# Moving the in-place f-block sums and differences of the down projection from VectorE to GpSimd, with the accumulating weight DMAs reordered into the same Pool loop

A Trainium2 kernel in raw Bass, reviewed for correctness before it was run.

## The reference

~~~python
import math
import jax, jax.numpy as jnp
from jax import lax
import numpy as np
D_MODEL = 1024
BATCH = 1
SEQ = 512
DEPTH = 1
HEAD_DIM = 64
D_MIX = D_MODEL
D_MOBA = D_MIX // 2
D_RET = D_MIX - D_MOBA
N_HEADS_MOBA = D_MOBA // HEAD_DIM
N_HEADS_RET = D_RET // HEAD_DIM
N_PROJ = 3 * D_MOBA + 4 * D_RET
MOBA_BLOCK = 256
MOBA_TOPK = 3
Q_BLOCK = 128
RET_CHUNK = 256
REL_BUCKETS = 32
REL_MAX_DIST = 128
ROPE_BASE = 10000.0
D_FF = ((8 * D_MODEL // 3 + 255) // 256) * 256
CONV_WIDTH = 3
EPS = 1e-6
NEG = -1e30
kernel_name = 'hybrid_moba_retention_block'
def rmsnorm(x, g):
    xf = x.astype(jnp.float32)
    y = xf * lax.rsqrt(jnp.mean(xf * xf, axis=-1, keepdims=True) + EPS)
    return (y * g.astype(jnp.float32)).astype(x.dtype)
def t5_bucket(rel):
    n = jnp.maximum(rel, 0)
    max_exact = REL_BUCKETS // 2
    n_f = jnp.maximum(n, 1).astype(jnp.float32)
    large = max_exact + (jnp.log(n_f / max_exact) / math.log(REL_MAX_DIST / max_exact)
                         * (REL_BUCKETS - max_exact)).astype(jnp.int32)
    large = jnp.minimum(large, REL_BUCKETS - 1)
    return jnp.where(n < max_exact, n, large)
def moba_attention(q, k, v, rel_bias):
    B, H, S, D = q.shape
    nb = S // MOBA_BLOCK
    n_sel = min(MOBA_TOPK, nb)
    scale = D ** -0.5
    kb = k.reshape(B, H, nb, MOBA_BLOCK, D)
    vb = v.reshape(B, H, nb, MOBA_BLOCK, D)
    k_mean = jnp.mean(kb.astype(jnp.float32), axis=3).astype(k.dtype)
    bias_t = rel_bias.T.astype(jnp.float32)
    head_ix = jnp.arange(H)[None, :, None, None, None]
    blk_pos = jnp.arange(MOBA_BLOCK, dtype=jnp.int32)
    gather = jax.vmap(jax.vmap(lambda blocks, ix: blocks[ix]))
    def one_query_block(i):
        q0 = i * Q_BLOCK
        qi = lax.dynamic_slice_in_dim(q, q0, Q_BLOCK, axis=2)
        t = q0 + jnp.arange(Q_BLOCK, dtype=jnp.int32)
        c = q0 // MOBA_BLOCK
        gate = jnp.einsum('bhqd,bhnd->bhqn', qi, k_mean).astype(jnp.float32)
        gate = jnp.where(jnp.arange(nb) < c, gate, -jnp.inf)
        _, idx = lax.top_k(gate, n_sel)
        valid = idx < c
        k_sel = gather(kb, idx)
        v_sel = gather(vb, idx)
        s_sel = jnp.einsum('bhqd,bhqnkd->bhqnk', qi, k_sel).astype(jnp.float32) * scale
        pos_sel = idx[..., None] * MOBA_BLOCK + blk_pos
        bias_sel = bias_t[head_ix, t5_bucket(t[:, None, None] - pos_sel)]
        s_sel = jnp.where(valid[..., None], s_sel + bias_sel, NEG)
        k_own = lax.dynamic_slice_in_dim(k, c * MOBA_BLOCK, MOBA_BLOCK, axis=2)
        v_own = lax.dynamic_slice_in_dim(v, c * MOBA_BLOCK, MOBA_BLOCK, axis=2)
        rel_own = t[:, None] - (c * MOBA_BLOCK + blk_pos)[None, :]
        s_own = jnp.einsum('bhqd,bhkd->bhqk', qi, k_own).astype(jnp.float32) * scale
        bias_own = bias_t[:, t5_bucket(rel_own)]
        s_own = jnp.where(rel_own >= 0, s_own + bias_own, NEG)
        logits = jnp.concatenate(
            [s_sel.reshape(B, H, Q_BLOCK, n_sel * MOBA_BLOCK), s_own], axis=-1)
        p = jax.nn.softmax(logits, axis=-1).astype(v.dtype)
        p_sel = p[..., :n_sel * MOBA_BLOCK].reshape(B, H, Q_BLOCK, n_sel, MOBA_BLOCK)
        p_own = p[..., n_sel * MOBA_BLOCK:]
        return (jnp.einsum('bhqnk,bhqnkd->bhqd', p_sel, v_sel)
                + jnp.einsum('bhqk,bhkd->bhqd', p_own, v_own))
    outs = lax.map(one_query_block, jnp.arange(S // Q_BLOCK, dtype=jnp.int32))
    return outs.transpose(1, 2, 0, 3, 4).reshape(B, H, S, D)
def rotary(x):
    S, D = x.shape[2], x.shape[3]
    inv = ROPE_BASE ** (-jnp.arange(0, D, 2, dtype=jnp.float32) / D)
    ang = jnp.arange(S, dtype=jnp.float32)[:, None] * inv[None, :]
    cos, sin = jnp.cos(ang), jnp.sin(ang)
    x1, x2 = x[..., :D // 2], x[..., D // 2:]
    return jnp.concatenate([x1 * cos - x2 * sin, x1 * sin + x2 * cos], axis=-1)
def retention(q, k, v, g):
    B, H, S, D = q.shape
    C = RET_CHUNK
    NC = S // C
    qf = rotary(q.astype(jnp.float32))
    kf = rotary(k.astype(jnp.float32)) * (D ** -0.5)
    vf = v.astype(jnp.float32)
    log_gamma = jnp.log(1.0 - 2.0 ** (-5.0 - jnp.arange(H, dtype=jnp.float32)))
    n = jnp.arange(C, dtype=jnp.float32)
    rel = n[:, None] - n[None, :]
    decay_mask = jnp.where(rel >= 0, jnp.exp(jnp.maximum(rel, 0.0)[None] * log_gamma[:, None, None]), 0.0)
    qc = qf.reshape(B, H, NC, C, D)
    kc = kf.reshape(B, H, NC, C, D)
    vc = vf.reshape(B, H, NC, C, D)
    scores = jnp.einsum('bhcnd,bhcmd->bhcnm', qc, kc) * decay_mask[None, :, None]
    y_inner = jnp.einsum('bhcnm,bhcme->bhcne', scores, vc)
    decay_end = jnp.exp((C - 1.0 - n)[None, :] * log_gamma[:, None])
    kv = jnp.einsum('bhcmd,bhcme->bhcde', kc * decay_end[None, :, None, :, None], vc)
    chunk_decay = jnp.exp(C * log_gamma)[None, :, None, None]
    def step(state, kv_c):
        return state * chunk_decay + kv_c, state
    _, r_prev = lax.scan(step, jnp.zeros((B, H, D, D), jnp.float32), jnp.moveaxis(kv, 2, 0))
    r_prev = jnp.moveaxis(r_prev, 0, 2)
    decay_start = jnp.exp((n + 1.0)[None, :] * log_gamma[:, None])
    y_cross = jnp.einsum('bhcnd,bhcde->bhcne', qc, r_prev) * decay_start[None, :, None, :, None]
    y = (y_inner + y_cross).reshape(B, H, S, D)
    mu = jnp.mean(y, axis=-1, keepdims=True)
    var = jnp.mean(jnp.square(y - mu), axis=-1, keepdims=True)
    y = (y - mu) * lax.rsqrt(var + EPS)
    y = y.transpose(0, 2, 1, 3).reshape(B, S, H * D)
    return (jax.nn.silu(g.astype(jnp.float32)) * y).astype(q.dtype)
def setup_inputs(seed: int = 0) -> dict:
    key = jax.random.key(seed)
    ks = jax.random.split(key, 12)
    L = DEPTH
    def nrm(k, shape, scale):
        return jax.random.normal(k, shape, jnp.float32) * scale
    return {
        'x': nrm(ks[0], (BATCH, SEQ, D_MODEL), 1.0),
        'norm_mix_pre': 1.0 + nrm(ks[1], (L, D_MODEL), 0.05),
        'w_in': nrm(ks[2], (L, D_MODEL, N_PROJ), D_MODEL ** -0.5),
        'rel_bias': nrm(ks[3], (REL_BUCKETS, N_HEADS_MOBA), 0.5),
        'w_out': nrm(ks[4], (L, D_MIX, D_MODEL), D_MIX ** -0.5),
        'norm_mix_post': 1.0 + nrm(ks[5], (L, D_MODEL), 0.05),
        'norm_ffn_pre': 1.0 + nrm(ks[6], (L, D_MODEL), 0.05),
        'w_up': nrm(ks[7], (L, D_MODEL, 2 * D_FF), D_MODEL ** -0.5),
        'conv_w': nrm(ks[8], (L, CONV_WIDTH, 2 * D_FF), CONV_WIDTH ** -0.5),
        'conv_b': nrm(ks[9], (L, 2 * D_FF), 0.02),
        'w_down': nrm(ks[10], (L, D_FF, D_MODEL), D_FF ** -0.5),
        'norm_ffn_post': 1.0 + nrm(ks[11], (L, D_MODEL), 0.05),
    }
def reference(x, norm_mix_pre, w_in, rel_bias, w_out, norm_mix_post,
              norm_ffn_pre, w_up, conv_w, conv_b, w_down, norm_ffn_post):
    B, S, _ = x.shape
    S_pad = -(-S // MOBA_BLOCK) * MOBA_BLOCK
    def heads(t, n_heads):
        return t.reshape(B, S_pad, n_heads, HEAD_DIM).transpose(0, 2, 1, 3)
    for l in range(DEPTH):
        h = rmsnorm(x, norm_mix_pre[l])
        proj = jnp.einsum('bsd,dn->bsn', h, w_in[l])
        proj = jnp.pad(proj, ((0, 0), (0, S_pad - S), (0, 0)))
        qa, ka, va, qr, kr, vr, gr = jnp.split(
            proj, np.cumsum([D_MOBA, D_MOBA, D_MOBA, D_RET, D_RET, D_RET])[:].tolist(), axis=-1)
        ya = moba_attention(heads(qa, N_HEADS_MOBA), heads(ka, N_HEADS_MOBA),
                            heads(va, N_HEADS_MOBA), rel_bias)
        ya = ya.transpose(0, 2, 1, 3).reshape(B, S_pad, D_MOBA)
        yr = retention(heads(qr, N_HEADS_RET), heads(kr, N_HEADS_RET),
                       heads(vr, N_HEADS_RET), gr)
        y = jnp.concatenate([ya, yr], axis=-1)[:, :S]
        y = jnp.einsum('bsn,nd->bsd', y, w_out[l])
        x = x + rmsnorm(y, norm_mix_post[l])
        h = rmsnorm(x, norm_ffn_pre[l])
        u = jnp.einsum('bsd,df->bsf', h, w_up[l])
        up = jnp.pad(u, ((0, 0), (CONV_WIDTH - 1, 0), (0, 0)))
        u = conv_b[l] + sum(conv_w[l, j] * up[:, j:j + S] for j in range(CONV_WIDTH))
        a, b = jnp.split(u, 2, axis=-1)
        f = jax.nn.gelu(a, approximate=True) * b
        y = jnp.einsum('bsf,fd->bsd', f, w_down[l])
        x = x + rmsnorm(y, norm_ffn_post[l])
    return x
_drawn_inputs = setup_inputs
def setup_inputs(seed=0):
    import zlib
    import numpy as np
    out = dict(_drawn_inputs(seed))
    spreads = {}
    factors = {'conv_b': 3.396}
    for name, (base, spread) in spreads.items():
        noise = np.random.default_rng([zlib.crc32(name.encode()), seed]).standard_normal(out[name].shape)
        drawn = base * np.exp(spread * noise) if base else spread * noise
        out[name] = __import__('jax').numpy.asarray(drawn.astype(out[name].dtype))
    for name, factor in factors.items():
        out[name] = (out[name] * factor).astype(out[name].dtype)
    return out
~~~

## The kernel before

This version passed the check below.

Parts that the change does not touch are left out, as marked.

~~~python
import math
from contextlib import ExitStack
import concourse.bass as bass
import numpy as np
from concourse import mybir
F32 = mybir.dt.float32
F32R = mybir.dt.float32r
ALU = mybir.AluOpType
ACT = mybir.ActivationFunctionType
AX = mybir.AxisListType
P = 128
SEQ, D = 512, 1024
HD = 64
HEADS = 8
DMIX = HEADS * HD
PAIRS = HEADS // 2
DFF = 2816
FT = DFF // P
KT = D // P
ST = SEQ // P
EPS = 1e-6
BUCKETS, MAX_DIST = 32, 128
VEC = SEQ + P
GROUPS = [1, 0, 2, 4, 3, 5, 6]
KA, QA, VA, KR, QR, VR, GR = range(7)
NU = 7
OUT0 = NU * PAIRS
UP0 = OUT0 + 2 * KT
SWEEP = FT // 2
SLOTS = 4
PLAIN = 2
UP_WHEN = {1: 0, 2: 4, 7: 5, 4: 9, 6: 10, 5: 13, 3: 15}
# ... lines 33 to 36 left out
UP_UNITS = [("plain", 0, j) for j in range(4)] + [u for _, u in sorted(_steady, key=lambda e: e[0]) if u not in _tail] + _tail
UP_AT = {u: n for n, u in enumerate(UP_UNITS)}
EARLY_DOWN = 4
PLAIN_DONE = UP_AT["plain", PLAIN - 1, 3] + 1
UP_LOADS = {1: (0, 0), 4: (1, 1), 2: (0, 1)}
UP_ADDS = {7: (1, 0), 6: (1, 1), 3: (0, 1), 5: (1, 0)}
UP_NEXT = {1: 7, 7: 6, 6: 3, 4: 5}
DOWN0 = UP0 + len(UP_UNITS) - EARLY_DOWN
COUPLES = 6
DOWN_UNITS = [(1, 0), (1, 1), (1, 2), (5, 0), (1, 3), (5, 1), (6, 0), (1, 4), (5, 2), (1, 5), (5, 3),
# ... lines 47 to 49 left out
TAIL_UNITS = 3
DOWN_AT = {u: n for n, u in enumerate(DOWN_UNITS)}
CHAINS = {"x": ((1, (0, 0)), (5, (0, 1)), (6, (1, 1)), (4, (1, 0))),
          "y": ((3, (1, 1)), (7, (0, 1))),
          "z": ((2, (1, 0)),)}
STAGE = {p: (c, k) for c, stages in CHAINS.items() for k, (p, _) in enumerate(stages)}
BLOCK = {p: b for stages in CHAINS.values() for p, b in stages}
CHAIN_ORDER = [(STAGE[p][0], g) for p, g in DOWN_UNITS if STAGE[p][1] == 0]
RAWS = 6
F_EARLY = {(2, 5): (0,), (2, 7): (1,), (2, 8): (2,), (2, 9): (3,), (2, 10): (4,), (5, 9): (5,), ("down", 0): (6,),
           (5, 10): (7,), (3, 10): (8,)}
F_DIFF = {(2, 4): 0, (2, 6): 1, (5, 7): 2, (5, 8): 3}
F_SLOTS = 17
# ... lines 63 to 99 left out
def adds_of_slot(n):
    return sum(raw_slot_of(m) == raw_slot_of(n) and is_added(m) for m in range(n + 1))
def before_in_slot(n):
    return max((m for m in range(n) if raw_slot_of(m) == raw_slot_of(n)), default=None)
def freed_at(n):
    return max((m + 1 for m in range(n) if slot_of(m) == slot_of(n)), default=0)
POOL_TO = 1
def lo_count(n):
    if n < POOL_TO:
        return n + 1
# ... lines 110 to 117 left out
def build(nc, x, norm_mix_pre, w_in, rel_bias, w_out, norm_mix_post, norm_ffn_pre, w_up,
          conv_w, conv_b, w_down, norm_ffn_post, rotary, decay, onehot, out):
    ctx = ExitStack()
    with ctx:
        def sb(name, shape, dt=F32):
            return ctx.enter_context(nc.sbuf_tensor(name, shape, dt))
        def sem(name):
            return ctx.enter_context(nc.semaphore(name))
# ... lines 126 to 149 left out
        with ExitStack() as below:
            below.enter_context(nc.sbuf_tensor("rows_below", [P, (FT - 4) * SEQ], F32))
            fy = below.enter_context(nc.sbuf_tensor("fy", [P, 2, SEQ], F32R))
        work = sb("work", [P, 11776])
        with ExitStack() as mixer:
            qsA, ksA, qsR, ksR = [mixer.enter_context(nc.sbuf_tensor(name, [P, 2, SEQ], F32R))
# ... lines 156 to 182 left out
        T_OF = {7: 0, 4: 1, 6: 2, 5: 3}
# ... lines 184 to 200 left out
        def finished(s, half):
            return last_gained[:, s, :] if s < 2 and not half else block_sum(s, half)
        def raw_unit(n):
            c = raw_of(n)
            return (late[:, c - 4, :] if c >= 4 else raw[:, c, :])[:, 0:512 * pairs_of(DOWN_UNITS[n][1])]
# ... lines 206 to 215 left out
        def t_block(p, part_):
# ... lines 217 to 219 left out
            return hT[:, part_, k:k + 4, 256 * right:256 * right + 256]
        def f_block(g, odd, half):
            t, w = 4 * g + odd, slice(half * 256, half * 256 + 256)
            return fT[:, t:t + 2 * pairs_of(g) - 1:2, w]
# ... lines 224 to 229 left out
        banks = ctx.enter_context(nc.psum_tensor("bank", [P, 8, 512], F32))
        bank = [banks[:, b, :] for b in range(8)]
        UNIT_BANK = [0, 1, 0, 1, 0, 1, 7]
        S_BANK, T_BANK, YA_BANK, YR_BANK = (2, 3), (4, 5), 6, 7
        O_BANK = [(0, 1), (5, 6), (2, 3), (4, 7)]
        H_BANK = [(2, 3), (4, 5), (6, 7), (2, 3)] + O_BANK
        UP_BANK = [(0, 1, 5, 6), (2, 3, 4, 7)]
        X_BANK, Y_BANK = [(0, 1), (2, 3), (4, 5)], [6, 7]
# ... lines 238 to 245 left out
        DOWN_BANK = {1: (0, 1), 5: (2, 3), 6: (6, 7), 4: (4, 5), 3: (2, 3), 7: (6, 7), 2: (0, 1)}
# ... lines 247 to 306 left out
        w_down_v = w_down[0].rearrange("(k p) n -> p k n", p=P)
        def up_block(block, i):
            value, half = block
            return w_up_v[:, 4 * half:4 * half + 4, value * DFF + i * (2 * P):value * DFF + (i + 1) * (2 * P)]
        def up_raw(n):
            c = raw_slot_of(n)
            return late[:, c - 4, :] if c >= 4 else raw[:, c, :]
        def w_block(p, g):
            odd, right = BLOCK[p]
            t = 4 * g + odd
            return w_down_v[:, t:t + 2 * pairs_of(g) - 1:2, right * 512:right * 512 + 512]
        bias_dram = nc.dram_tensor("bias_vectors", (HEADS, VEC), F32, kind="Internal")
# ... lines 319 to 327 left out
        def _(sp):
            def load_x(s):
                sp.dma_start(xs[:, s, :], x[0, s * P:(s + 1) * P, :]).then_inc(x_loaded[s], 16)
            def load(n, i, per_turn, source, k_major=True):
                c = slot_of(n)
                if not (isinstance(i, int) and freed_at(n + i * per_turn) == 0):
                    m = n if isinstance(i, int) else n + per_turn
                    last_unit = freed_at(m + (i * per_turn if isinstance(i, int) else 0)) - 1
                    sp.wait_ge(lo_sem(last_unit), at_turn(lambda k: lo_count(freed_at(k) - 1), n, i, per_turn))
                    if not isinstance(i, int):
                        sp.sem_inc(load_granted, 1)
                dst = raw[:, c, :]
                if k_major:
                    dst = dst.rearrange("p (k n) -> p k n", n=source.shape[-1])
                sp.dma_start(dst, source).then_inc(raw_loaded[c], 16)
            def load_turn(i, j0=0, j1=NU):
                for j in range(j0, j1):
# ... lines 345 to 376 left out
            for n in range(UP0 + 4, UP0 + len(UP_UNITS)):
# ... lines 378 to 380 left out
                if before_in_slot(n) is not None:
                    sp.wait_ge(w_lo, lo_count(before_in_slot(n)))
                block = plain_block(*unit[1:]) if unit[0] == "plain" else up_block(UP_LOADS[unit[0]], unit[1])
                sp.dma_start(up_raw(n).rearrange("p (k n) -> p k n", n=block.shape[-1]), block).then_inc(raw_loaded[c], 16)
            for n, (p, g) in enumerate(DOWN_UNITS):
                if STAGE[p][1]:
                    continue
                c = raw_of(n)
                sp.wait_ge(w_lo, lo_count(before_in_slot(down_n(n))))
                sp.dma_start(raw_unit(n), w_block(p, g)).then_inc(raw_loaded[c], 16)
                if (p, g) == (1, COUPLES - 1):
                    sp.wait_ge(vtap0, FT)
                    sp.dma_start(gains[:, 1, :], norm_ffn_post[0].partition_broadcast(P)).then_inc(gains3_loaded, 16)
            for s, half in ((2, 0), (2, 1), (3, 0), (3, 1), (0, 1), (0, 0), (1, 1), (1, 0)):
# ... lines 395 to 399 left out
        def _(pool):
# ... lines 401 to 409 left out
            for low in (klA, klR):
                nc.gpsimd.memset(low.bitcast(F32), 0.0).then_inc(low_cleared, 1)
            def row_rstd(t, src):
                nc.gpsimd.tensor_scalar(meansq[:, t:t + 1], src, 1.0 / D, EPS, ALU.mult, ALU.add).then_inc(ms_done, 1)
                pool.wait_ge(ms_done, t + 1)
                nc.gpsimd.tensor_tensor(rstd[:, t:t + 1], meansq[:, t:t + 1], neghalf[:, 0:1], ALU.pow).then_inc(rstd_done, 1)
            def out_rstd(t):
                pool.wait_ge(o_sq, 2 * t + 2)
                nc.gpsimd.tensor_scalar(meansq[:, 8 + t:9 + t], osum[:, t, 0:1], osum[:, t, 1:2], EPS,
                                        ALU.add, ALU.add).then_inc(o_ms, 1)
                pool.wait_ge(o_ms, t + 1)
                nc.gpsimd.tensor_tensor(rstd[:, 8 + t:9 + t], meansq[:, 8 + t:9 + t], neghalf[:, 0:1],
                                        ALU.pow).then_inc(o_rstd, 1)
            def split_lo(n):
                c = slot_of(n)
                pool.wait_ge(w_hi, n + 1)
                nc.gpsimd.tensor_tensor(ws[:, c, 1, :], raw[:, c, :], ws[:, c, 0, :].bitcast(F32),
                                        ALU.subtract).then_inc(w_lo_pool, 1)
            def x_rstd(s):
                pool.wait_ge(sq_done, s + 1)
# ... lines 430 to 438 left out
            def group_rstd(k):
                pool.wait_ge(r_var, k + 1)
                nc.gpsimd.tensor_scalar(gms[:], gvar[:], 1.0 / HD, EPS, ALU.mult, ALU.add).then_inc(r_ms, 1)
                pool.wait_ge(r_ms, k + 1)
                nc.gpsimd.tensor_tensor(grstd[:], gms[:], neghalf[:], ALU.pow).then_inc(r_rstd, 1)
            def rotary_sum(i, side):
                pool.wait_ge(sin_done, 2 * i + side + 1)
                nc.gpsimd.tensor_tensor(rotc, rotc, rots, ALU.add).then_inc(rotated, 1)
            def double_keys(keys, hi, signal, i):
                pool.wait_ge(hi, 2 * i + 1)
                for h in range(2):
                    own, other = slice(HD * h, HD * h + HD), slice(HD * (1 - h), HD * (1 - h) + HD)
                    nc.gpsimd.tensor_copy(keys[other, h, :], keys[own, h, :]).then_inc(signal, 1)
                    pool.wait_ge(signal, 2 * i + h + 1)
            pool.wait_ge(w_lo_pool, POOL_TO)
            for i in range(PAIRS):
                if i:
                    pool.wait_ge(a_biased, 8 * i)
                pool.dma_start(btab, window(bias_dram, 2 * i, 2)).then_inc(btab_loaded, 16)
                double_keys(ksA, aq_hi, aq_double, i)
                if i:
                    pool.wait_ge(r_decayed, 8 * i)
                pool.dma_start(dtab, window(decay.tensor, 2 * i, 2)).then_inc(dtab_loaded, 16)
                if i:
                    group_rstd(i - 1)
                rotary_sum(i, 0)
                double_keys(ksR, rq_hi, rq_double, i)
                rotary_sum(i, 1)
            group_rstd(PAIRS - 1)
            pool.wait_ge(h_rows, ST)
            pool.wait_ge(vR_turned, PAIRS)
            pool.dma_start(gains[:, 0, :], norm_ffn_pre[0].partition_broadcast(P)).then_inc(gains2_loaded, 16)
            for pair in ((0, 1), (2, 3)):
                for s in pair:
                    out_rstd(s)
                for s in pair:
                    pool.wait_ge(sq_done, ST + s + 1)
                    row_rstd(ST + s, sumsq[:, ST + s:ST + s + 1])
            for n, unit in enumerate(UP_UNITS):
                if unit[0] not in UP_NEXT:
                    continue
                p, i = UP_NEXT[unit[0]], unit[1]
                m = UP0 + UP_AT[p, i]
                pool.wait_ge(raw_loaded[raw_slot_of(m)], 16 * loads_of_slot(m))
                pool.wait_ge(w_lo, lo_count(UP0 + n))
                pool.dma_start(up_raw(m).rearrange("p (k n) -> p k n", k=4), up_block(UP_ADDS[p], i),
                               accum_op=ALU.add).then_inc(raw_added[raw_slot_of(m)], 16)
            for n, (p, g) in enumerate(DOWN_UNITS):
                if not STAGE[p][1]:
                    continue
                c = raw_of(n)
                pool.wait_ge(w_lo, lo_count(before_in_slot(down_n(n))))
                pool.dma_start(raw_unit(n), w_block(p, g), accum_op=ALU.add).then_inc(raw_added[c], 16)
            for k, s in enumerate((2, 3, 0, 1)):
                pool.wait_ge(block_sq, (4, 6, 7, 8)[k])
                nc.gpsimd.tensor_scalar(meansq[:, 12 + s:13 + s], osum[:, ST + s, 0:1], osum[:, ST + s, 1:2], EPS,
                                        ALU.add, ALU.add).then_inc(d_ms, 1)
                pool.wait_ge(d_ms, k + 1)
                nc.gpsimd.tensor_tensor(rstd[:, 12 + s:13 + s], meansq[:, 12 + s:13 + s], neghalf[:, 0:1],
                                        ALU.pow).then_inc(d_rstd, 1)
        @block.tensor
        def _(pe):
            def three(dst, st_hi, st_lo, mv_hi, mv_lo, p, start, stop, onto=False):
                st, mv = ((st_hi, mv_hi), (st_hi, mv_lo), (st_lo, mv_hi))[p]
                return nc.tensor.matmul(dst, st, mv, start=start, stop=stop, skip_group_check=onto)
            def turn_rows(t):
                banks = H_BANK[t]
                pe.wait_ge(h_rows, t + 1)
                for half in range(2):
                    if t == 3:
                        pe.wait_ge(h_lo, 2)
                    for k in range(4):
                        c = (4 * half + k) * P
                        ins = nc.tensor.transpose(bank[banks[half]][:, k * P:(k + 1) * P],
                                                  hrow[:, t % 2, c:c + P], ident[:])
                    ins.then_inc(h_turned, 1)
            def column_unit(n, dst, m0, m1, part=slice(0, SEQ), finish=True):
                c = slot_of(n)
                for m in range(m0, m1):
                    k, p = divmod(m, 3)
                    cols = slice(k * P, (k + 1) * P)
                    ins = three(dst[:, part], ws[:, c, 0, cols], ws[:, c, 1, cols], hT[:, 0, k, part], hT[:, 1, k, part],
                                p, m == 0, m == 23)
                if m1 == 24 and finish:
                    ins.then_inc(unit_done, 1)
            def warm(n):
                for m in range(n):
                    nc.tensor.matmul(bank[0][:, 0:P], ident[:], ident[:], start=True, stop=True)
            FRONT, BACK = slice(0, SEQ // 2), slice(SEQ // 2, SEQ)
            def project(i, j, m0, m1):
                if m0 == 0:
                    first = isinstance(i, int) and i == 0
                    pe.wait_ge(lo_sem(j) if first else w_lo, at_turn(lo_count, j, i, NU))
                    if j == 0 and not first:
                        pe.wait_ge(cos_done, 2 * i)
# ... lines 534 to 674 left out
            turn_rows(3)
            pe.wait_ge(w_lo, 1)
            term(1, 2, FRONT, False, True)
            pe.wait_ge(taps_loaded, 16)
# ... lines 679 to 701 left out
            def out_rows(pass_, m0, m1):
                for m in range(m0, m1):
# ... lines 704 to 706 left out
                    if r == 0:
                        pe.wait_ge(lo_sem(n), lo_count(n))
                        if pass_ == 0 and k < PAIRS:
                            pe.wait_ge(a_ylo, k + 1)
# ... lines 711 to 752 left out
            for j in range(4):
                if j == 0:
                    pe.wait_ge(h_lo, 2 * ST + 4)
                pe.wait_ge(w_lo, lo_count(UP0 + j))
                column_unit(UP0 + j, bank[UP_BANK[0][j]], 0, 12, FRONT)
                if j >= 2:
# ... lines 759 to 763 left out
            def up_product(n):
                p, i = UP_UNITS[n]
                c, done = slot_of(UP0 + n), i - PLAIN
                pe.wait_ge(w_lo, lo_count(UP0 + n))
                if p in T_OF:
                    pe.wait_ge(t_lo, T_OF[p] + 1)
# ... lines 770 to 810 left out
            def down_unit(n):
                p, g = DOWN_UNITS[n]
                pe.wait_ge(w_lo, lo_count(down_n(n)))
                pe.wait_ge(f_lo, n + 1)
                for r in range(2):
                    ins = down_rows(n, r)
# ... lines 817 to 819 left out
            for n in range(4, len(UP_UNITS)):
                kind, i = UP_UNITS[n][:2]
                if kind == "plain":
                    j = UP_UNITS[n][2]
                    pe.wait_ge(w_lo, lo_count(UP0 + n))
                    if j == 0:
                        pe.wait_ge(t_sum, 8)
                    column_unit(UP0 + n, bank[UP_BANK[i][j]], 0, 24)
                elif kind == "down":
                    if i == 0:
                        pe.wait_ge(gtap0, FT - 4)
                    if DOWN_UNITS[i] == (5, 0):
                        pe.wait_ge(gtap0, FT - 2)
                    down_unit(i)
                else:
                    up_product(n).then_inc(unit_done, 1)
            for n, (p, g) in enumerate(DOWN_UNITS[:-TAIL_UNITS]):
# ... lines 837 to 840 left out
                if g == 0 and p == 4:
                    pe.wait_ge(gtap0, FT)
                if g == 0 and p == 3:
                    pe.wait_ge(fifth_copied, 2)
# ... lines 845 to 850 left out
            for n in tail:
                pe.wait_ge(w_lo, lo_count(down_n(n)))
                pe.wait_ge(f_lo, n + 1)
                ins = down_rows(n, 0)
            ins.then_inc(first_half, 1)
# ... lines 856 to 859 left out
        def _(act):
            def split_hi(n, i=0, per_turn=0):
                c = slot_of(n)
                act.wait_ge(raw_loaded[c], at_turn(lambda m: 16 * loads_of_slot(m), n, i, per_turn))
                if not (isinstance(i, int) and freed_at(n + i * per_turn) == 0):
                    act.wait_ge(unit_done, at_turn(freed_at, n, i, per_turn))
# ... lines 866 to 1170 left out
            SQUARES = ((0, 1), (1, 1), (2, 0), (2, 1), (3, 0), (3, 1), (0, 0), (1, 0))
# ... lines 1172 to 1189 left out
            AHEAD = 4
# ... lines 1191 to 1224 left out
        def _(dve):
            def f32(ap):
                return ap.bitcast(F32)
            def split_lo(n, i=0, per_turn=0):
                c = slot_of(n)
                dve.wait_ge(w_hi, at_turn(lambda m: m + 1, n, i, per_turn))
                nc.vector.tensor_tensor(ws[:, c, 1, :], raw[:, c, :], f32(ws[:, c, 0, :]), ALU.subtract).then_inc(w_lo, 1)
            def normed_rows(t):
                dve.wait_ge(rstd_done, t + 1)
# ... lines 1234 to 1237 left out
            def h_low(t):
                banks = H_BANK[t]
                s = t % ST
                for half in range(2):
# ... lines 1242 to 1245 left out
                    nc.vector.tensor_tensor(hT[:, 1, 4 * half:4 * half + 4, s * P:(s + 1) * P],
                                            bank[banks[half]][:].rearrange("p (k c) -> p k c", k=4),
                                            f32(hT[:, 0, 4 * half:4 * half + 4, s * P:(s + 1) * P]),
                                            ALU.subtract).then_inc(h_lo, 1)
            dve.wait_ge(gains_loaded, 16)
            normed_rows(0)
# ... lines 1252 to 1261 left out
            def gate_finish(k):
                dve.wait_ge(gate_tanh, k + 1)
                nc.vector.tensor_scalar(gate, gate, 0.5, 0.5, ALU.mult, ALU.add).then_inc(gate_sigmoid, 1)
                dve.wait_ge(gate_sigmoid, k + 1)
                nc.vector.tensor_tensor(gate, bank[UNIT_BANK[GR]][:], gate, ALU.mult).then_inc(gate_ready, 1)
# ... lines 1267 to 1292 left out
            def ret_center(k):
                dve.wait_ge(r_rows, k + 1)
                nc.vector.tensor_reduce(gsum[:], grouped(bank[YR_BANK][:]), AX.X, ALU.add).then_inc(r_sum, 1)
                dve.wait_ge(r_sum, k + 1)
                nc.vector.tensor_scalar(gneg[:], gsum[:], -1.0 / HD, None, ALU.mult).then_inc(r_neg, 1)
                dve.wait_ge(r_neg, k + 1)
                nc.vector.tensor_tensor(grouped(centered), grouped(bank[YR_BANK][:]), spread(gneg[:]),
                                        ALU.add).then_inc(r_centered, 1)
            def ret_variance(k):
                dve.wait_ge(r_sq, k + 1)
                nc.vector.tensor_reduce(gvar[:], grouped(squares), AX.X, ALU.add).then_inc(r_var, 1)
            def ret_norm(k):
                dve.wait_ge(r_rstd, k + 1)
# ... lines 1306 to 1313 left out
            def ret_low(k):
                dve.wait_ge(r_yhi, k + 1)
                nc.vector.tensor_tensor(y_slice(1, k + PAIRS), gated, f32(y_slice(0, k + PAIRS)),
                                        ALU.subtract).then_inc(r_ylo, 1)
            def bias_and_max(i, u, first):
                h, w = u % 2, width(moba_block(u)[1])
# ... lines 1320 to 1326 left out
                nc.vector.tensor_tensor_reduce(out=probs[:, u % 4, 0:w], in0=bank[S_BANK[u % 2]][:, 0:w],
                                               in1=btab[:, h, 0:w], scale=-0.125, scalar=3.0e38, op0=ALU.add,
                                               op1=ALU.min, accum_out=negmax[:, u:u + 1]).then_inc(a_biased, 1)
            def normalise(i, u):
                w = width(moba_block(u)[1])
# ... lines 1332 to 1343 left out
            def mixer_turn(i, first):
# ... lines 1345 to 1384 left out
                dve.wait_ge(a_yhi, i + 1)
                nc.vector.tensor_tensor(y_slice(1, i), bank[YA_BANK][:], f32(y_slice(0, i)), ALU.subtract).then_inc(a_ylo, 1)
            mixer_turn(0, True)
            with dve.Fori(1, PAIRS) as i:
# ... lines 1389 to 1413 left out
            def out_residual(s):
# ... lines 1415 to 1418 left out
                for half in range(2):
                    cols = slice(half * 512, half * 512 + 512)
                    nc.vector.scalar_tensor_tensor(xs[:, s, cols], orow[:, s % 2, cols], rstd[:, 8 + s:9 + s],
                                                   xs[:, s, cols], ALU.mult, ALU.add).then_inc(x_added, 1)
            dve.wait_ge(gains2_loaded, 16)
            for k in range(KT):
# ... lines 1425 to 1452 left out
            def gate_taps(i, r, src):
                c = ca[:, r, :]
                dve.wait_ge(gtap2, 2 * i + r + 1)
                nc.vector.scalar_tensor_tensor(c[:, 1:SEQ], src[:, 0:SEQ - 1], tap(2 * i + r, 1), c[:, 1:SEQ],
                                               ALU.mult, ALU.add).then_inc(gtap1, 1)
                dve.wait_ge(gtap1, 2 * i + r + 1)
                nc.vector.scalar_tensor_tensor(c[:, 2:SEQ], src[:, 0:SEQ - 2], tap(2 * i + r, 0), c[:, 2:SEQ],
                                               ALU.mult, ALU.add).then_inc(gtap0, 1)
            def value_taps(i, r, src):
                c = cb[:, r, :]
                dve.wait_ge(vtap2, 2 * i + r + 1)
                nc.vector.scalar_tensor_tensor(c[:, 1:SEQ], src[:, 0:SEQ - 1], tap(FT + 2 * i + r, 1), c[:, 1:SEQ],
                                               ALU.mult, ALU.add).then_inc(vtap1, 1)
                dve.wait_ge(vtap1, 2 * i + r + 1)
                nc.vector.scalar_tensor_tensor(c[:, 2:SEQ], src[:, 0:SEQ - 2], tap(FT + 2 * i + r, 0), c[:, 2:SEQ],
                                               ALU.mult, ALU.add).then_inc(vtap0, 1)
            def f_tile(i, r):
                dve.wait_ge(gelu_done, 2 * i + r + 1)
                dve.wait_ge(vtap0, 2 * i + r + 1)
                nc.vector.tensor_tensor(fT[:, 2 * i + r, :], ca[:, r, :], cb[:, r, :], ALU.mult).then_inc(f_ready, 1)
            def f_tiles(i):
                dve.wait_ge(gelu_done, 2 * i + 2)
                dve.wait_ge(vtap0, 2 * i + 2)
                nc.vector.tensor_tensor(fT[:, 2 * i:2 * i + 2, :], ca[:], cb, ALU.mult).then_inc(f_ready, 2)
            def up_split_lo(n):
                c = slot_of(UP0 + n)
                dve.wait_ge(w_hi, UP0 + n + 1)
                nc.vector.tensor_tensor(ws[:, c, 1, :], up_raw(UP0 + n), f32(ws[:, c, 0, :]), ALU.subtract).then_inc(w_lo, 1)
            def c11(i):
                dve.wait_ge(p1_kept, i - PLAIN + 1)
                here = both(x_pair(i), 0, 256)
                nc.vector.tensor_tensor(here, here, s1[(i - PLAIN) % 3], ALU.add).then_inc(c11_done, 1)
            def up_sum(n):
                p, i = UP_UNITS[n][:2]
# ... lines 1487 to 1491 left out
                if p == 6:
                    dve.wait_ge(p4_kept, done + 1)
                    if done:
                        dve.wait_ge(vtap0, 2 * i)
                    nc.vector.tensor_tensor(vneg[:, :, 0:256], sums, kept4, ALU.add).then_inc(v_left, 1)
                if p == 5:
                    dve.wait_ge(p7_kept, done + 1)
                    nc.vector.tensor_tensor(vneg[:, :, 256:512], sums, kept7[done % 2], ALU.add).then_inc(v_right, 1)
                if p == 3:
                    c11(i)
# ... lines 1502 to 1519 left out
                if p == "down" and i >= 2:
                    value_row(SWEEP - 1, i - 2)
                if p == 4 and i > PLAIN and not end:
                    gate_row(i - 1, 0)
                if p == 6 and i > PLAIN:
                    gate_row(i - 1, 0 if end else 1)
                if (p, i) == ("down", 0):
                    gate_row(SWEEP - 2, 1)
                if p == 7 and i - 2 >= PLAIN:
                    f_tiles(i - 2)
                if (p, i) == ("down", 1):
                    f_tiles(SWEEP - 2)
            def value_row(i, r):
                value_taps(i, r, vneg[:, r, :])
            def gate_row(i, r):
                gate_taps(i, r, bank[x_pair(i)[r]][:])
            def block_sums(r):
                here = slice(r * P, (r + 1) * P)
                first, second = [bank[b][:].rearrange("p (k c) -> p k c", k=4) for b in H_BANK[ST + 2 + r]]
                t3, t4, t2n, t1n = [t[:, :, here] for t in tF]
                dve.wait_ge(h_kept, 2 * r + 2)
                dve.wait_ge(h_hi, 2 * (ST + 2 + r) + 2)
                nc.vector.tensor_tensor(t1n, hF[:, 0:4, here], first, ALU.subtract).then_inc(t_sum, 1)
                dve.wait_ge(t_sum, 4 * r + 1)
                nc.vector.scalar_tensor_tensor(t2n, second, -1.0, t1n, ALU.mult, ALU.subtract).then_inc(t_sum, 1)
                dve.wait_ge(t_sum, 4 * r + 2)
                nc.vector.scalar_tensor_tensor(t3, t2n, -1.0, hF[:, 0:4, here], ALU.mult, ALU.subtract).then_inc(t_sum, 1)
                nc.vector.scalar_tensor_tensor(t4, t2n, -1.0, hF[:, 4:8, here], ALU.mult, ALU.subtract).then_inc(t_sum, 1)
            def blocks_lo(m):
                p = (7, 4, 6, 5)[m]
                dve.wait_ge(t_hi, m + 1)
                nc.vector.tensor_tensor(t_block(p, 1), tF[m], f32(t_block(p, 0)), ALU.subtract).then_inc(t_lo, 1)
            def f_lo_of(n):
                f_share_lo(n)
                f_sum_of(n)
            def f_share_lo(n):
                g = DOWN_UNITS[n][1]
                dve.wait_ge(f_hi, n + 1)
                nc.vector.tensor_tensor(two(f_unit(n, 1), g), f_operand(n), f32(two(f_unit(n, 0), g)),
                                        ALU.subtract).then_inc(f_lo, 1)
            def f_sum_of(n):
                p, g = DOWN_UNITS[n]
                a11, a12, a21, a22 = f_block(g, 0, 0), f_block(g, 1, 0), f_block(g, 0, 1), f_block(g, 1, 1)
                if p == 5:
                    dve.wait_ge(f_lo, n + 1)
                    nc.vector.tensor_tensor(a11, a21, a11, ALU.add).then_inc(f_sum2, 1)
                if p == 6:
                    dve.wait_ge(f_lo, n + 1)
                    nc.vector.tensor_tensor(a21, a11, a12, ALU.subtract).then_inc(f_sum4, 1)
                if p == 4:
                    dve.wait_ge(f_lo, n + 1)
                    nc.vector.tensor_tensor(a22, a11, a22, ALU.subtract).then_inc(f_sum3, 1)
            def f_difference(g):
                dve.wait_ge(f_ready, min(4 * g + 4, FT))
                nc.vector.tensor_tensor(f_block(g, 0, 1), f_block(g, 1, 1), f_block(g, 0, 1), ALU.subtract).then_inc(f_diff, 1)
            def down_lo(n):
                c, w = slot_of(down_n(n)), 512 * pairs_of(DOWN_UNITS[n][1])
                dve.wait_ge(w_hi, down_n(n) + 1)
                nc.vector.tensor_tensor(ws[:, c, 1, 0:w], raw_unit(n), f32(ws[:, c, 0, 0:w]), ALU.subtract).then_inc(w_lo, 1)
            def rows_wait(p, r):
                if r == 0:
                    dve.wait_ge(first_half, 1 + sorted(range(1, 8), key=lambda q: DOWN_AT[q, COUPLES - 1]).index(p))
                else:
                    dve.wait_ge(unit_done, DOWN0 + DOWN_AT[p, COUPLES - 1] + 1)
            def e_sums():
                for r in range(2):
                    rows_wait(6, r)
                    dve.wait_ge(first_copied, r + 1)
                    nc.vector.tensor_tensor(e_sum[:, r, :], first_sum[:, r, :], bank[DOWN_BANK[6][r]][:],
                                            ALU.subtract).then_inc(e_done, 1)
            def g_sums():
                for r in range(2):
                    dve.wait_ge(fifth_copied, r + 1)
                    dve.wait_ge(e_done, r + 1)
                    nc.vector.tensor_tensor(g_sum[:, r, :], e_sum[:, r, :], g_sum[:, r, :], ALU.add).then_inc(g_done, 1)
            def e4_sums():
                for r in range(2):
                    rows_wait(4, r)
                    dve.wait_ge(g_done, r + 1)
                    nc.vector.tensor_tensor(e_sum[:, r, :], e_sum[:, r, :], bank[DOWN_BANK[4][r]][:],
                                            ALU.add).then_inc(e4_done, 1)
            def add_block(s, half, p, src):
                r = s % 2
                rows_wait(p, r)
                nc.vector.tensor_tensor(block_sum(s, half), src[:, r, :], bank[DOWN_BANK[p][r]][:],
                                        ALU.add).then_inc(block_done, 1)
            SQUARES = ((0, 1), (1, 1), (2, 0), (2, 1), (3, 0), (3, 1), (0, 0), (1, 0))
            def gain(s, half):
                dve.wait_ge(block_sq, SQUARES.index((s, half)) + 1)
                src = bank[DOWN_BANK[2][s]][:] if s < 2 and not half else block_sum(s, half)
                nc.vector.scalar_tensor_tensor(finished(s, half), src, -1.0 if half else 1.0,
                                               gains[:, 1, half * 512:half * 512 + 512],
                                               ALU.mult, ALU.mult).then_inc(down_gained, 1)
            def residual(s, half, gained):
                dve.wait_ge(d_rstd, (2, 3, 0, 1).index(s) + 1)
                dve.wait_ge(down_gained, gained)
                nc.vector.scalar_tensor_tensor(finished(s, half), finished(s, half), rstd[:, 12 + s:13 + s],
                                               xs[:, s, half * 512:half * 512 + 512],
                                               ALU.mult, ALU.add).then_inc(down_added, 1)
            for r in range(2):
                block_sums(r)
            AHEAD = 4
            for n in range(len(UP_UNITS)):
                up_sum(n)
                if unit_of(UP0 + n + AHEAD)[0] == "down":
                    down_lo(unit_of(UP0 + n + AHEAD)[1])
                else:
                    up_split_lo(n + AHEAD)
                up_post(n)
                if n < 4:
                    blocks_lo(n)
                if UP_UNITS[n] in F_DIFF:
                    f_difference(F_DIFF[UP_UNITS[n]])
                for m in F_EARLY.get(UP_UNITS[n], ()):
                    if n + 1 < len(UP_UNITS):
                        f_lo_of(m)
            last = {p: DOWN_AT[p, COUPLES - 1] for p in range(1, 8)}
            late_share, = F_EARLY[UP_UNITS[-1]]
            gate_row(SWEEP - 1, 0)
            gate_row(SWEEP - 1, 1)
            f_share_lo(late_share)
            for n in range(AHEAD + EARLY_DOWN, len(DOWN_UNITS)):
                if n == last[6] + 4:
                    e_sums()
                    g_sums()
                if n == AHEAD + EARLY_DOWN + 1:
                    f_tiles(SWEEP - 1)
                down_lo(n)
                if n == AHEAD + EARLY_DOWN + 2:
                    f_sum_of(late_share)
                    f_difference(COUPLES - 2)
                if n == AHEAD + EARLY_DOWN + 4:
                    f_difference(COUPLES - 1)
                for m in shares_at(n):
                    f_lo_of(m)
                if n == last[4] + 3:
                    e4_sums()
                    dve.wait_ge(gains3_loaded, 16)
                if n == last[3] + 4:
                    for r in range(2):
                        dve.wait_ge(g_done, r + 1)
                        add_block(r, 1, 3, g_sum)
                if n == last[3] + 5:
                    gain(0, 1)
                    gain(1, 1)
                if n == last[7] + 3:
                    for r in range(2):
                        dve.wait_ge(e4_done, r + 1)
                        add_block(2 + r, 0, 7, e_sum)
                        add_block(2 + r, 1, 7, g_sum)
                if n == last[7] + 4:
                    gain(2, 0)
                    gain(2, 1)
                if n == last[7] + 5:
                    gain(3, 0)
                    gain(3, 1)
            for r in range(2):
                residual(2 + r, 0, 2 * r + 3)
                residual(2 + r, 1, 2 * r + 4)
            gain(0, 0)
            residual(0, 1, 7)
            residual(0, 0, 7)
            gain(1, 0)
            residual(1, 1, 8)
            residual(1, 0, 8)
def rotary_table():
    inv = np.float32(10000.0) ** (-np.arange(0, HD, 2, dtype=np.float32) / np.float32(HD))
    ang = (np.arange(SEQ, dtype=np.float32)[None, :] * inv.astype(np.float32)[:, None]).astype(np.float64)
    cos = np.tile(np.cos(ang), (4, 1))
# ... lines 1689 to 1702 left out
_INS = ["x", "norm_mix_pre", "w_in", "rel_bias", "w_out", "norm_mix_post", "norm_ffn_pre", "w_up",
        "conv_w", "conv_b", "w_down", "norm_ffn_post"]
def kernel(**inputs):
# ... lines 1706 to 1713 left out
    for name, a in given:
        arrays[f"in_{name}_dram"] = a
        args.append(nc.dram_tensor(f"in_{name}_dram", a.shape, _mybir.dt.from_np(a.dtype), kind="ExternalInput").ap())
    args.append(nc.dram_tensor("out_0_dram", (1, SEQ, D), _mybir.dt.float32, kind="ExternalOutput").ap())
# ... lines 1718 to 1721 left out
~~~

## The change

The down projection uses a Winograd-style scheme whose left operands are differences and sums formed in place in `fT`. The change takes `f_difference` and `f_sum_of` off the busy Vector queue and runs them on GpSimd. The Pool program is rewritten so that each accumulating weight DMA (`add_after`) and each f operation is issued in the sequence in which VectorE reaches the matching split. Explicit waits on `f_diff` and `f_sum2` order the sums that feed one another.

~~~diff
--- before.py
+++ after.py
@@ -473,23 +473,55 @@
                     out_rstd(s)
                 for s in pair:
                     pool.wait_ge(sq_done, ST + s + 1)
                     row_rstd(ST + s, sumsq[:, ST + s:ST + s + 1])
-            for n, unit in enumerate(UP_UNITS):
-                if unit[0] not in UP_NEXT:
-                    continue
-                p, i = UP_NEXT[unit[0]], unit[1]
-                m = UP0 + UP_AT[p, i]
-                pool.wait_ge(raw_loaded[raw_slot_of(m)], 16 * loads_of_slot(m))
-                pool.wait_ge(w_lo, lo_count(UP0 + n))
-                pool.dma_start(up_raw(m).rearrange("p (k n) -> p k n", k=4), up_block(UP_ADDS[p], i),
-                               accum_op=ALU.add).then_inc(raw_added[raw_slot_of(m)], 16)
-            for n, (p, g) in enumerate(DOWN_UNITS):
-                if not STAGE[p][1]:
-                    continue
-                c = raw_of(n)
-                pool.wait_ge(w_lo, lo_count(before_in_slot(down_n(n))))
-                pool.dma_start(raw_unit(n), w_block(p, g), accum_op=ALU.add).then_inc(raw_added[c], 16)
+            def add_after(n):
+                if n < UP0 + len(UP_UNITS) and UP_UNITS[n - UP0][0] in UP_NEXT:
+                    p, i = UP_NEXT[UP_UNITS[n - UP0][0]], UP_UNITS[n - UP0][1]
+                    m = UP0 + UP_AT[p, i]
+                    pool.wait_ge(raw_loaded[raw_slot_of(m)], 16 * loads_of_slot(m))
+                    pool.wait_ge(w_lo, lo_count(n))
+                    pool.dma_start(up_raw(m).rearrange("p (k n) -> p k n", k=4), up_block(UP_ADDS[p], i),
+                                   accum_op=ALU.add).then_inc(raw_added[raw_slot_of(m)], 16)
+                for m, (p, g) in enumerate(DOWN_UNITS):
+                    if STAGE[p][1] and before_in_slot(down_n(m)) == n:
+                        pool.wait_ge(w_lo, lo_count(n))
+                        pool.dma_start(raw_unit(m), w_block(p, g), accum_op=ALU.add).then_inc(raw_added[raw_of(m)], 16)
+            def f_difference(g):
+                pool.wait_ge(f_ready, min(4 * g + 4, FT))
+                nc.gpsimd.tensor_tensor(f_block(g, 0, 1), f_block(g, 1, 1), f_block(g, 0, 1), ALU.subtract).then_inc(f_diff, 1)
+            def f_sum_of(n):
+                p, g = DOWN_UNITS[n]
+                a11, a12, a21, a22 = f_block(g, 0, 0), f_block(g, 1, 0), f_block(g, 0, 1), f_block(g, 1, 1)
+                if p == 5:
+                    pool.wait_ge(f_lo, n + 1)
+                    pool.wait_ge(f_diff, g + 1)
+                    nc.gpsimd.tensor_tensor(a11, a21, a11, ALU.add).then_inc(f_sum2, 1)
+                if p == 6:
+                    pool.wait_ge(f_lo, n + 1)
+                    pool.wait_ge(f_sum2, g + 1)
+                    nc.gpsimd.tensor_tensor(a21, a11, a12, ALU.subtract).then_inc(f_sum4, 1)
+                if p == 4:
+                    pool.wait_ge(f_lo, n + 1)
+                    pool.wait_ge(f_sum2, g + 1)
+                    nc.gpsimd.tensor_tensor(a22, a11, a22, ALU.subtract).then_inc(f_sum3, 1)
+            AHEAD = 4
+            for n in range(AHEAD):
+                add_after(UP0 + n)
+            for n in range(len(UP_UNITS)):
+                add_after(UP0 + n + AHEAD)
+                if UP_UNITS[n] in F_DIFF:
+                    f_difference(F_DIFF[UP_UNITS[n]])
+                for m in F_EARLY.get(UP_UNITS[n], ()):
+                    f_sum_of(m)
+            for n in range(AHEAD + EARLY_DOWN, len(DOWN_UNITS)):
+                add_after(DOWN0 + n)
+                if n == AHEAD + EARLY_DOWN + 2:
+                    f_difference(COUPLES - 2)
+                if n == AHEAD + EARLY_DOWN + 4:
+                    f_difference(COUPLES - 1)
+                for m in shares_at(n):
+                    f_sum_of(m)
             for k, s in enumerate((2, 3, 0, 1)):
                 pool.wait_ge(block_sq, (4, 6, 7, 8)[k])
                 nc.gpsimd.tensor_scalar(meansq[:, 12 + s:13 + s], osum[:, ST + s, 0:1], osum[:, ST + s, 1:2], EPS,
                                         ALU.add, ALU.add).then_inc(d_ms, 1)
@@ -1549,30 +1581,12 @@
                 p = (7, 4, 6, 5)[m]
                 dve.wait_ge(t_hi, m + 1)
                 nc.vector.tensor_tensor(t_block(p, 1), tF[m], f32(t_block(p, 0)), ALU.subtract).then_inc(t_lo, 1)
             def f_lo_of(n):
-                f_share_lo(n)
-                f_sum_of(n)
-            def f_share_lo(n):
                 g = DOWN_UNITS[n][1]
                 dve.wait_ge(f_hi, n + 1)
                 nc.vector.tensor_tensor(two(f_unit(n, 1), g), f_operand(n), f32(two(f_unit(n, 0), g)),
                                         ALU.subtract).then_inc(f_lo, 1)
-            def f_sum_of(n):
-                p, g = DOWN_UNITS[n]
-                a11, a12, a21, a22 = f_block(g, 0, 0), f_block(g, 1, 0), f_block(g, 0, 1), f_block(g, 1, 1)
-                if p == 5:
-                    dve.wait_ge(f_lo, n + 1)
-                    nc.vector.tensor_tensor(a11, a21, a11, ALU.add).then_inc(f_sum2, 1)
-                if p == 6:
-                    dve.wait_ge(f_lo, n + 1)
-                    nc.vector.tensor_tensor(a21, a11, a12, ALU.subtract).then_inc(f_sum4, 1)
-                if p == 4:
-                    dve.wait_ge(f_lo, n + 1)
-                    nc.vector.tensor_tensor(a22, a11, a22, ALU.subtract).then_inc(f_sum3, 1)
-            def f_difference(g):
-                dve.wait_ge(f_ready, min(4 * g + 4, FT))
-                nc.vector.tensor_tensor(f_block(g, 0, 1), f_block(g, 1, 1), f_block(g, 0, 1), ALU.subtract).then_inc(f_diff, 1)
             def down_lo(n):
                 c, w = slot_of(down_n(n)), 512 * pairs_of(DOWN_UNITS[n][1])
                 dve.wait_ge(w_hi, down_n(n) + 1)
                 nc.vector.tensor_tensor(ws[:, c, 1, 0:w], raw_unit(n), f32(ws[:, c, 0, 0:w]), ALU.subtract).then_inc(w_lo, 1)
@@ -1627,30 +1641,23 @@
                     up_split_lo(n + AHEAD)
                 up_post(n)
                 if n < 4:
                     blocks_lo(n)
-                if UP_UNITS[n] in F_DIFF:
-                    f_difference(F_DIFF[UP_UNITS[n]])
                 for m in F_EARLY.get(UP_UNITS[n], ()):
                     if n + 1 < len(UP_UNITS):
                         f_lo_of(m)
             last = {p: DOWN_AT[p, COUPLES - 1] for p in range(1, 8)}
             late_share, = F_EARLY[UP_UNITS[-1]]
             gate_row(SWEEP - 1, 0)
             gate_row(SWEEP - 1, 1)
-            f_share_lo(late_share)
+            f_lo_of(late_share)
             for n in range(AHEAD + EARLY_DOWN, len(DOWN_UNITS)):
                 if n == last[6] + 4:
                     e_sums()
                     g_sums()
                 if n == AHEAD + EARLY_DOWN + 1:
                     f_tiles(SWEEP - 1)
                 down_lo(n)
-                if n == AHEAD + EARLY_DOWN + 2:
-                    f_sum_of(late_share)
-                    f_difference(COUPLES - 2)
-                if n == AHEAD + EARLY_DOWN + 4:
-                    f_difference(COUPLES - 1)
                 for m in shares_at(n):
                     f_lo_of(m)
                 if n == last[4] + 3:
                     e4_sums()
~~~

## The check

The check is the build for the chip, then a run in the instruction-level simulator with its race detector on. The run must end, and the outputs must be finite and agree with the reference within bounds. The ways it can end:

A. it passes
B. a data race: two accesses to the same memory (SBUF, PSUM or DRAM) that nothing orders, a PSUM bank conflict among them
C. a semaphore race: a wait that different increments can meet, or an increment or clear that is not ordered with a wait and can change what the wait sees
D. deadlock or hang: instructions wait on each other for ever, whether the build finds the cycle, the simulator stops, or the run times out
E. NaN or inf turns up in an output or on the way
F. wrong values: finite, but they differ from the reference by more than the check allows
G. a read of memory that was never written or still holds another tile's data, or an access out of bounds
H. the build refuses the kernel: no space, an operand or instruction that the hardware rules do not allow, or a check of the builder such as low-precision accumulation
I. the chip stops the program with an error

## The review, before the run

**Deadlock, the largest risk.** Pool used to issue only adds here. It now also waits on `f_ready` and `f_lo`, so a blocked sum holds back later weight adds.

- VectorE trip n runs the split of unit n+4, then `up_post`, then `f_lo_of`. Pool trip n runs `add_after(UP0 + n + AHEAD)`, whose `w_lo` wait is met by that split, then `f_difference`, then `f_sum_of`.
- Each Pool operation therefore sits where the old VectorE program had it, or earlier.
- In the down loop, `add_after(DOWN0 + n)` follows `down_lo(n)`, and `f_difference(4)` and `f_difference(5)` stay at n = 10 and n = 12. `f_difference(5)` needs `f_ready` 22, which `f_tiles(SWEEP - 1)` supplies at n = 9.
- The late share is unit 8 if `(3, 10)` closes `UP_UNITS`, that is (5, 2). Its sum moves from n = 10 to just after the up loop. It needs `f_lo` 9, which VectorE posts before `down_lo(8)`, and `f_diff` 3, posted at (5, 7).
- Any order that completed before, with adds issued as soon as `w_lo` allows, still completes. The visible chain spacing in the down list is at least three units, for example (1,0) at 0 and (5,0) at 3.

**Coverage of the adds.** The first loop covers UP0 to UP0+3. The second reaches UP0+L+3, which is DOWN0+7 because `DOWN0 = UP0 + len(UP_UNITS) - EARLY_DOWN`. The third starts at DOWN0+8. No source unit is skipped or repeated. Within a raw slot the order is unchanged, and each add still waits for the previous unit's low split.

**Races on `fT`, per couple g.**
- `f_difference` reads a22 and a21 and writes a21. The wait `f_ready >= min(4g+4, FT)` covers all tiles of the couple.
- p = 5 overwrites a11. `f_lo >= n+1` implies that (1,g), earlier in the list, was read by ScalarE (through `f_hi`) and by VectorE. The operand d is covered by `f_diff >= g+1`.
- p = 6 overwrites a21, the d that p = 5 consumed. `f_lo` covers the split reads, and `f_sum2 >= g+1` covers Pool's own read and the new a11.
- p = 4 overwrites a22. `f_lo` covers its split. `f_sum2` comes after `f_diff`, so Pool's earlier read of a22 is done.
- VectorE no longer performs the sums, yet its `f_lo_of` reads them. It waits on `f_hi`, which ScalarE posts after reading the same operand. ScalarE was already a cross-engine consumer of `f_diff` and the `f_sum` semaphores, so its waits should carry over, although its code is not shown.

**Semaphore counts.** `f_diff` and `f_sum2`, `f_sum3`, `f_sum4` each have Pool as their only incrementer in the code shown, in order of g. `f_lo` and `f_ready` stay VectorE only. F_EARLY 0..8 followed by `shares_at` keeps `f_lo` order equal to unit order on both engines.

**Hardware rules.** The operands are fp32 SBUF views `fT[:, t:...:2, w]`, with no PSUM operand, which the Trainium skill's PSUM page forbids to GpSimd. All operands cover the same partitions, so the core-to-core hazard on the GPSIMD page does not arise; explicit semaphores separate the dependent operations anyway.

**Numerics.** The arithmetic and operand order are the same in fp32. Exact in-place aliasing already appears in `rotary_sum`.

**Least trusted place.** Lines outside the listing place `block_sum`, `e_sum`, `g_sum` and the f slots. If a late VectorE write such as `add_block(r, 1, 3, g_sum)` reused an even `fT` tile, Pool's read in the last p = 4 sum would be ordered with it only through the last p = 7 share. The up-phase buffers that fall free (`ca`, `cb`, `vneg` and others) look like enough room, so such reuse seems unlikely.

Chances: A 82%, B 7%, C 2%, D 4%, E 0.5%, F 2%, G 0.5%, H 1.5%, I 0.5%.

Forecast: A

## The result

The version passed the check. It also gave the right result on a Trainium2 chip.

## Which parts matter

Each of these was run through the same check:

- the change without its part at lines 477 to 491 (from `for n, unit in enumerate(UP_UNITS):`) of the kernel before: deadlocked ("DeadlockException: Deadlock detected! / simulate(): machine quiescent with 43 timeline(s) still parked — deadlock: /   core 0 I-252: parked on SemWait { wait: SyncWait { sync_type: semaphore, id: 146, ant_name: Some("w_lo"), wait_mode: sem_ge_imm, wait_value: Some(107), wait_reg: None }, receive_overhead_ns: 0 }")
- the change without its part at lines 1560 to 1574 (from `def f_sum_of(n):`) of the kernel before: passed the check

## Why

The change moves writers of `fT` to another engine and places blocking waits on the queue that issues the accumulating weight DMAs. The risks are a deadlock between the two queues and an overwrite that nothing orders.

**The move needs the Pool part.** In the run that kept the old add loops, the shown code had nobody left to increment `f_diff`, `f_sum2`, `f_sum4` and `f_sum3`, and it deadlocked. In code order on VectorE, a trip runs its weight split first and `f_lo_of(m)` later. `f_lo_of` parks at `dve.wait_ge(f_hi, n + 1)` if ScalarE's high half does not come. The splits of later trips then never run, and they are the incrementers of `w_lo` there. That fits the parked `w_lo` wait for 107. The ScalarE waits are in lines left out, and the message does not name the engine of I-252.

**Queue order.** VectorE's up trip n splits unit n+4, then runs `up_post(n)`, then `f_lo_of`. Pool trip n runs `add_after(UP0 + n + AHEAD)`, then the f operations. The add that prepares unit m is issued at the Pool trip of its source s, which is s−4. VectorE needs unit m at trip m−4, and s < m. Apart from SP's loads and the counts that Pool posts itself, what blocks Pool up to that add is the splits up to the source's and the f operations of earlier trips, and VectorE serves all of these before trip m−4. The down loop has the same shape without the offset.

The f waits sit where VectorE had the operations itself. Had their `f_ready` or `f_lo` signals come later in VectorE's queue, the version before would have stopped itself. The sum of the late share is the one that moves earlier. Its `f_lo` comes from `f_lo_of(late_share)`, ahead of VectorE's down loop.

Setting `AHEAD` to 0 in the Pool program would issue the add after an up unit from UP0+4 on four trips later. With a chain distance under four and an f wait on the trip before, each queue could then wait for the other (not run).

**Overwrites.**
- `pool.wait_ge(f_lo, n + 1)` stands before each in-place sum. VectorE posts `f_lo` after reading the operand and after waiting for `f_hi`, so both halves are taken before Pool writes. Without it the overwrite of a11 would be ordered behind those reads by nothing but what other Pool waits, such as the adds' `w_lo`, happen to imply, and a race could follow (not run).
- `f_difference` waits for `min(4 * g + 4, FT)` tiles: 20 for g = 4 and 22 for g = 5. `f_tiles(SWEEP - 1)` completes 22 at n = 9, and Pool needs it at n = 12.
- `f_diff` orders d before the p = 5 sum. `f_sum2` orders the new a11 before the p = 6 and p = 4 sums. Earlier waits may already imply these two; no run removes them.

**Coverage.** The adds run from UP0 to UP0+3, then to UP0+L+3, which is DOWN0+7, then from DOWN0+8. None is lost or doubled.

**Numerics.** Operands, their order and the ALU operation are the same as on VectorE.

**What the evidence does not settle.** The run that kept the old VectorE definitions passed, but nothing calls them in that version, so it says nothing about ordering. No run removes a single wait from the new Pool part or changes the order within it. ScalarE's waits, `f_operand`, `shares_at` and the placement of buffers over `fT` are left out; the pass covers them without explaining them.

## On a chip

A simulator pass may leave open how the eight Pool cores order consecutive instructions, which the Trainium skill's page "GPSIMD Engine Reference" says program order does not settle when one core reads partitions that another wrote. In the code shown every moved operation uses the same full partition range, and the dependent ones wait on semaphores. The version also gave the right result on a Trainium2 chip, in the run reported.

## The review in hindsight

The forecast was right. The step that decided it was placing both queues trip by trip and concluding that "Each Pool operation therefore sits where the old VectorE program had it, or earlier", together with the count showing that the add ranges meet at DOWN0+7 and DOWN0+8.

One link was loose. "Any order that completed before, with adds issued as soon as `w_lo` allows, still completes" is asserted, although the adds now stand behind f waits and need not be issued as soon as `w_lo` allows. The tighter argument is that the add for unit m is issued at Pool trip s−4, before VectorE's trip m−4. What Pool waits for before that comes from earlier VectorE work, from SP's loads or from Pool itself. For the two queues shown this needs s < m rather than the chain spacing of three, with `AHEAD` in place; ScalarE's order is left out.

The overwrite analysis per couple was sound and rested on the right line, `pool.wait_ge(f_lo, n + 1)`. The doubt about later reuse of `fT` memory was properly left open, since the buffer placement is left out.

## What to carry to other kernels

When in-place work moves to another engine, list every semaphore it increments and check that the new queue posts each one. Here the run without the new Pool part deadlocked. If the new queue also issues other work, walk every queue involved trip by trip and show that each blocking wait is served by something earlier than what depends on it. Keep a completion wait in front of every overwrite of bytes that another engine reads or writes, unless an earlier wait already implies it, because the engines are independent processors and only semaphores order them.
